# A change to a kernel

A Trainium2 kernel in raw Bass. Each change is traced through the code before it is run; then its result is given, and at the end why.

## The inputs

From the reference program:

~~~python
D_MODEL = 1024
BATCH = 1
SEQ = 512
DEPTH = 1
DEC_BATCH = 8
DEC_SEQ = 1
PAST_LEN = 4096
PAGE_SIZE = 128
RET_HEADS = 4
RET_QK_DIM = D_MODEL // 16
RET_V_DIM = D_MODEL // 8
RET_WIDTH = RET_HEADS * RET_V_DIM
CHUNK = 128
ROPE_BASE = 10000.0
POOL_WINDOWS = (2, 4, 8, 16)
POOL_GROUPS = len(POOL_WINDOWS)
POOL_WIDTH = D_MODEL - RET_WIDTH
POOL_GROUP_DIM = POOL_WIDTH // POOL_GROUPS
POOL_BUF = max(POOL_WINDOWS) - 1
Q_W = RET_HEADS * RET_QK_DIM
K_W = RET_HEADS * RET_QK_DIM
V_W = RET_WIDTH
G_W = RET_WIDTH
IN_WIDTH = Q_W + K_W + V_W + G_W + POOL_WIDTH
SPLITS = [Q_W, Q_W + K_W, Q_W + K_W + V_W, Q_W + K_W + V_W + G_W]
MIX_WIDTH = RET_WIDTH + POOL_WIDTH
N_EXPERTS = 64
TOP_K = 8
N_EXPERT_GROUPS = 8
TOP_GROUPS = 4
EXPERT_DIM = D_MODEL // 4
SHARED_DIM = EXPERT_DIM
ROUTE_SCALE = 2.5
MOE_BLOCK = 1024
EPS = 1e-6
kernel_name = 'hybrid_retention_pool_moe_step'
_drawn_inputs = setup_inputs
def setup_inputs(seed: int = 0) -> dict:
    key = jax.random.key(seed)
    ks = jax.random.split(key, 28)
    f32 = jnp.float32
    def nrm(k, shape, scale):
        return jax.random.normal(k, shape, f32) * scale
    return {
        'x_prompt': nrm(ks[0], (BATCH, SEQ, D_MODEL), 1.0),
        'x_sample': nrm(ks[1], (DEC_BATCH, DEC_SEQ, D_MODEL), 1.0),
        'c_prompt': nrm(ks[2], (BATCH, D_MODEL), 1.0),
        'c_sample': nrm(ks[3], (DEC_BATCH, D_MODEL), 1.0),
        'state_ret': nrm(ks[4], (DEPTH, DEC_BATCH, RET_HEADS, RET_QK_DIM, RET_V_DIM), 1.0),
        'state_pool': nrm(ks[5], (DEPTH, DEC_BATCH, POOL_BUF, POOL_WIDTH), 1.0),
        'norm1': 1.0 + nrm(ks[6], (DEPTH, D_MODEL), 0.02),
        'norm2': 1.0 + nrm(ks[7], (DEPTH, D_MODEL), 0.02),
        'norm_f': 1.0 + nrm(ks[8], (D_MODEL,), 0.02),
        'w_ada': nrm(ks[9], (DEPTH, D_MODEL, 6 * D_MODEL), 0.02),
        'b_ada': nrm(ks[10], (DEPTH, 6 * D_MODEL), 0.02),
        'w_in': nrm(ks[11], (DEPTH, D_MODEL, IN_WIDTH), D_MODEL ** -0.5),
        'w_out': nrm(ks[12], (DEPTH, MIX_WIDTH, D_MODEL), MIX_WIDTH ** -0.5),
        'w_pool': nrm(ks[13], (DEPTH, POOL_GROUPS, POOL_GROUP_DIM, POOL_GROUP_DIM), POOL_GROUP_DIM ** -0.5),
        'pool_scale': 1.0 + nrm(ks[14], (DEPTH, POOL_WIDTH), 0.1),
        'w_router': nrm(ks[15], (DEPTH, D_MODEL, N_EXPERTS), D_MODEL ** -0.5),
        'router_bias': nrm(ks[16], (DEPTH, N_EXPERTS), 0.01),
        'w_exp_gate': nrm(ks[17], (DEPTH, N_EXPERTS, D_MODEL, EXPERT_DIM), D_MODEL ** -0.5),
        'w_exp_up': nrm(ks[18], (DEPTH, N_EXPERTS, D_MODEL, EXPERT_DIM), D_MODEL ** -0.5),
        'w_exp_down': nrm(ks[19], (DEPTH, N_EXPERTS, EXPERT_DIM, D_MODEL), EXPERT_DIM ** -0.5),
        'w_sh_gate': nrm(ks[20], (DEPTH, D_MODEL, SHARED_DIM), D_MODEL ** -0.5),
        'w_sh_up': nrm(ks[21], (DEPTH, D_MODEL, SHARED_DIM), D_MODEL ** -0.5),
        'w_sh_down': nrm(ks[22], (DEPTH, SHARED_DIM, D_MODEL), SHARED_DIM ** -0.5),
    }
def setup_inputs(seed=0):
    import zlib
    import numpy as np
    out = dict(_drawn_inputs(seed))
    spreads = {}
    factors = {}
    for name, (base, spread) in spreads.items():
        noise = np.random.default_rng([zlib.crc32(name.encode()), seed]).standard_normal(out[name].shape)
        drawn = base * np.exp(spread * noise) if base else spread * noise
        out[name] = __import__('jax').numpy.asarray(drawn.astype(out[name].dtype))
    for name, factor in factors.items():
        out[name] = (out[name] * factor).astype(out[name].dtype)
    return out
~~~

## The kernel

This version passes the check below. Parts that the changes do not touch are left out, as marked.

~~~python
from contextlib import ExitStack
import numpy as np
import concourse.bass as bass
from concourse import mybir
F32 = mybir.dt.float32
BF16 = mybir.dt.bfloat16
I32 = mybir.dt.int32
ALU = mybir.AluOpType
ACT = mybir.ActivationFunctionType
AX_X = mybir.AxisListType.X
ds = bass.ds
P = 128
D = 1024
KD = D // P
SEQ = 512
NS = 8
NTOK = SEQ + NS
NT = 5
# ... lines 19 to 25 left out
PAD = 16
NE = 64
EF = 256
EPS = 1e-6
NCH = 12
# ... lines 31 to 169 left out
    put("before", np.tile((np.arange(8)[None, :] < np.arange(8)[:, None]).reshape(1, 64), (P, 1)))
# ... lines 171 to 185 left out
    def __init__(self, eng, sem, start=0):
        self.eng, self.sem, self.start, self.n = eng, sem, start, 0
# ... lines 188 to 195 left out
def build(nc, I, O):
    ctx = ExitStack()
    with ctx:
        def sem(name):
            return ctx.enter_context(nc.semaphore(name))
        arena = ctx.enter_context(nc.sbuf_tensor("arena", [P, ARENA], F32))
# ... lines 202 to 222 left out
        mod = view(mod_at, (6 * D,))
        bcA_at, bcB_at, bcG_at = place(D), place(D), place(D)
        bcA, bcB, bcG = (view(a, (D,)) for a in (bcA_at, bcB_at, bcG_at))
# ... lines 226 to 229 left out
        M = place(4 * NTOK + 4 * (PAD + NTOK) + 4 * NTOK + 8 * NTOK)
# ... lines 231 to 233 left out
        def const(name, n=None, rows=P):
            n = C_SIZES[name] if n is None else n
            at = CST + C_AT[name]
            if name in LATE:
                at = LATE_AT + C_AT[name] - C_W
            return arena[0:rows, at:at + n]
# ... lines 240 to 250 left out
        gT = view(M, (4, NTOK))
        uT = view(M + 4 * NTOK, (4, PAD + NTOK))
        pT = view(M + 4 * NTOK + 4 * (PAD + NTOK), (4, NTOK))
        catT = view(M + 8 * NTOK + 4 * (PAD + NTOK), (8, NTOK))
        xg = view(M, (2, D))
# ... lines 256 to 312 left out
        scores = view(small_route, (NT, NE))
# ... lines 314 to 357 left out
        tablef = view(bcA_at, (2, NITEM), rows=1)
        g2_sample = bcB[0:NS, :]
# ... lines 360 to 365 stand in the diff
        s_ada, s_bada = [sem(f"ada_in{i}") for i in range(4)], sem("ada_bias_in")
        s_wgu, s_wqkv, s_wout = sem("w_gu_in"), sem("w_qkv_in"), sem("w_out_in")
# ... lines 368 to 370 left out
        s_adam, s_modv = sem("ada_products"), sem("mod_rows")
        s_ssq, s_var, s_std = sem("x_squares"), sem("x_var"), sem("x_std")
        s_bcm, s_bcs = sem("broadcast_products"), sem("broadcast_in_sbuf")
        s_hb, s_hTm, s_hTs = sem("h_rows"), sem("hT_done"), sem("hT_in_sbuf")
        s_gum, s_gsig, s_gv, s_uv = sem("gu_products"), sem("g_sigmoid"), sem("g_silu"), sem("u_in_sbuf")
        s_qkvm, s_vs, s_rot, s_kd = sem("qkv_products"), sem("v_in_sbuf"), sem("qk_rotated"), sem("k_decayed")
# ... lines 377 to 387 stand in the diff
        s_h2, s_h2T, s_h2Ts = sem("h2_rows_made"), sem("h2T_done"), sem("h2T_in_sbuf")
        s_rm, s_scr, s_msk, s_posm = sem("router_products"), sem("scores"), sem("chosen"), sem("slot_sums")
# ... lines 390 to 401 left out
        s_x3, s_fs, s_fv, s_fsd, s_out = (sem(n) for n in ("x3", "x3_squares", "x3_var", "x3_std", "out_rows"))
# ... lines 403 to 409 stand in the diff
            n = int(np.prod(dims))
            v = bank[i][0:rows, 0:n]
            if len(dims) == 2:
                v = v.rearrange("p (a b) -> p a b", b=dims[1])
            elif len(dims) == 3:
                v = v.rearrange("p (a b c) -> p a b c", b=dims[1], c=dims[2])
            return v
        def wait_y_free(eng, n, before):
            if before is not None:
# ... lines 419 to 426 stand in the diff
            return mod[0:rows, n * D:(n + 1) * D]
# ... lines 428 to 430 left out
        def _(sp):
# ... lines 432 to 440 left out
            sp.dma_start(mod[0:9, :], I["b_ada"][0].partition_broadcast(9)).then_inc(s_bada, 16)
            sp.dma_start(nrm[:, 0, :], I["norm1"][0].partition_broadcast(9)).then_inc(s_nrm, 16)
            sp.dma_start(nrm[:, 1, :], I["norm2"][0].partition_broadcast(9)).then_inc(s_nrm, 16)
# ... lines 444 to 465 left out
            sp.wait_ge(s_modv, 6)
# ... lines 467 to 473 left out
            sp.wait_ge(s_gum, 16)
# ... lines 475 to 484 stand in the diff
            sp.wait_ge(s_stv, 16)
# ... lines 486 to 491 left out
            sp.wait_ge(s_pc, 8)
            sp.dma_start(w_rt, I["w_router"][0].rearrange("(p k) e -> p k e", k=KD)).then_inc(s_rt, 16)
            for a in range(2):
                dst = O["ret_s"][0].rearrange("s (a b) d v -> a b d s v", b=2)
                for b in range(2):
                    sp.dma_start(dst[a, b], S0[64 * b:64 * b + 64, :, a, :]).then_inc(s_store, 16)
# ... lines 498 to 502 left out
            sp.wait_ge(s_cat, NT)
# ... lines 504 to 512 left out
            def load_gate_up(e, q):
                for i in range(2):
                    sp.dma_start(gu_w[q][:, i].unsqueeze(1), eg[i][:, ds(e, 1)]).then_inc(s_guw[q], 16)
            def load_down(e, q):
                sp.dma_start(dn_w[q].unsqueeze(1), ed[:, ds(e, 1)]).then_inc(s_dnw[q], 16)
# ... lines 518 to 523 left out
            sp.wait_ge(s_wo, NT)
            for n in range(2):
# ... lines 526 to 535 stand in the diff
            early = [expert(LOADS[n][0]) for n in (3, 4)]
            store_shared(2)
# ... lines 538 to 554 left out
            sp.dma_start(bcA, I["norm_f"].partition_broadcast(P)).then_inc(s_nf, 16)
# ... lines 556 to 574 left out
            for i, t in enumerate(END_ORDER):
                sp.wait_ge(s_out, i + 1)
                dst = O["y_p"][0, t * P:(t + 1) * P, :] if t < 4 else O["y_s"].rearrange("b s d -> (b s) d")
                sp.dma_start(dst, yin[0:ROWS[t], t, :]).then_inc(s_ost, 16)
# ... lines 579 to 582 left out
        def _(pool):
# ... lines 584 to 587 left out
            ins.then_inc(s_pad, 1)
# ... lines 589 to 591 left out
            pool.wait_ge(s_pad, 1)
# ... lines 593 to 595 left out
            for g, w in enumerate(POOL_W):
# ... lines 597 to 604 left out
                last.then_inc(s_pool, 1)
                pool.wait_ge(s_pool, g + 1)
# ... lines 607 to 615 stand in the diff
            pool.dma_start(sums[NTOK + 512:2 * NTOK, :], xg[0:NS, 0, :]).then_inc(s_zst, 16)
            pool.wait_ge(s_sca, 16)
# ... lines 618 to 620 left out
            def gather(w, par):
# ... lines 622 to 627 left out
                pool.indirect_dma_start(out=xg[:, par, :], out_offset=None, in_=h2_dram,
# ... lines 629 to 665 left out
        def _(pe):
            mm = pe.matmul
# ... lines 668 to 674 left out
            def ada_rows(c):
                pe.wait_ge(s_ada[c % 4], 16 * (c // 4 + 1))
                if c >= 2:
                    pe.wait_ge(s_modv, c if c >= 10 else c - 1)
                for h in range(2):
                    for j in range(4):
                        k = 2 * j + h
                        ins = mm(bank[ADA_BANK[c]][32 * j:32 * j + 9, :], csT[:, k, :], ada[c][:, k, :],
                                 start=(h == 0), stop=(h == 1), tile_position=(0, 32 * j))
                ins.then_inc(s_adam, 1)
            def sample_product(b, left, right, n, k, last):
                for j in range(4):
                    ins = mm(bank[b][32 * j:32 * j + NS, 0:n], left, right[:, k, j * n:(j + 1) * n],
                             start=(k == 0), stop=(k == last), tile_position=(0, 32 * j))
# ... lines 689 to 697 stand in the diff
            pe.wait_ge(s_modv, 2)
            broadcast(1, 0)
            ada_rows(3)
            pe.wait_ge(s_modv, 4)
            broadcast(0, 1)
            def transposes(src, rows, banks, done):
                sv = src.rearrange("p (q k) -> p k q", k=KD)
                for k in range(KD):
                    b = bv(banks[k // 4], 4, rows)
# ... lines 707 to 713 left out
            pe.wait_ge(s_bcs, 4)
# ... lines 715 to 729 left out
            def qkv(t, part):
                if part == 0:
                    if t == 0:
                        pe.wait_ge(s_wqkv, 16)
                        pe.wait_ge(s_uv, 8)
                        pe.wait_ge(s_bcs, 4)
                    if t >= 2:
                        pe.wait_ge(s_rot, t - 1)
                        pe.wait_ge(s_vs, t - 1)
                b = 2 * (t % 2)
                R = ROWS[t]
                for k in (2 * part, 2 * part + 1):
                    if t == 4:
                        ins = sample_product(b, hT[:, k, tcols(4)], w_qkv, 256, k, KD - 1)
                    for f in range(2 if t < 4 else 0):
                        ins = mm(bank[b + f][0:R, :], hT[:, k, tcols(t)], w_qkv[:, k, f * 512:(f + 1) * 512],
                                 start=(k == 0), stop=(k == KD - 1))
                if part == 3:
                    ins.then_inc(s_qkvm, 1)
            def qk_transposes(t):
# ... lines 750 to 756 stand in the diff
                for j in range(4):
                    ins = pe.transpose(b[:, j, :], qk_sb[0:R, t % 2, j * P:(j + 1) * P], ident[0:R, 0:R])
                ins.then_inc(s_qkT, 1)
            def retention_scores(t):
                pe.wait_ge(s_kTs, t + 1)
                pe.wait_ge(s_qTz, t + 1)
                pe.wait_ge(s_ul, 1)
                for h in range(H):
                    ins = mm(bank[5][:, h * P:(h + 1) * P], kT[:, h // 2, :], qTz[:, h, :], start=True, stop=True)
                ins.then_inc(s_scm, 1)
            def retention_out(t):
                pe.wait_ge(s_sc, t + 1)
                pe.wait_ge(s_vs, t + 1)
                pe.wait_ge(s_qTd, t + 1)
                if t >= 1:
                    pe.wait_ge(s_stv, 4 * t)
                    pe.wait_ge(s_on, t)
                for h in range(H):
                    o = bank[6][:, h * P:(h + 1) * P]
                    mm(o, scT[:, h, :], v_sb[:, t % 2, h * P:(h + 1) * P], start=True, stop=(t == 0))
                    if t >= 1:
                        ins = mm(o, qTd[:, h, :], St[:, h // 2, :], start=False, stop=True)
                pe.wait_ge(s_kd, t + 1)
                pe.wait_ge(s_p8s, 1)
                for a in range(2):
                    ins = mm(bank[7][:, a * 256:(a + 1) * 256], kd[:, a * P:(a + 1) * P],
                             v_sb[:, t % 2, a * 256:(a + 1) * 256], start=True, stop=True)
                ins.then_inc(s_o, 1)
            def o_transposes(t):
                R = ROWS[t]
                pe.wait_ge(s_on, t + 1)
                if t == 4:
# ... lines 789 to 795 stand in the diff
            qkv(0, 0)
            for g in range(4):
# ... lines 798 to 802 left out
            for part in range(1, 4):
                qkv(0, part)
            pe.wait_ge(s_p8, 1)
            pe.wait_ge(s_modv, 10)
            b = bv(7, 4, NS)
# ... lines 808 to 810 left out
            def outer(i):
                a, s4 = i // 2, i % 2
                if i == 0:
                    pe.wait_ge(s_k8, 1)
                    pe.wait_ge(s_rot, 5)
                    pe.wait_ge(s_vs, 5)
# ... lines 817 to 819 left out
                for j in range(4):
                    for b in range(2):
                        h = 2 * a + b
                        ins = mm(bank[4 + i % 2][64 * b:64 * b + 64, j * P:(j + 1) * P],
                                 kd8[:, 4 * s4 + j, h * 64:(h + 1) * 64], v_sb[0:NS, 0, h * P:(h + 1) * P],
                                 start=True, stop=True, tile_position=(0, 64 * b))
                ins.then_inc(s_outer, 1)
# ... lines 827 to 833 stand in the diff
                                 start=(s == 0), stop=(s == NS - 1), tile_position=(0, 32 * h))
                ins.then_inc(s_o, 1)
            def pool_product(i):
                g, f = i // 2, i % 2
                if i == 0:
                    pe.wait_ge(s_p8s, 1)
# ... lines 840 to 877 stand in the diff
                R = ROWS[t]
                if t >= 2:
                    pe.wait_ge(s_x2, 2 * (t - 1))
                for k in range(KD):
                    if t == 4:
                        ins = sample_product(b, catT[:, k, tcols(4)], w_out, 256, k, KD - 1)
                    for f in range(2 if t < 4 else 0):
                        ins = mm(bank[b + f][0:R, :], catT[:, k, tcols(t)], w_out[:, k, f * 512:(f + 1) * 512],
                                 start=(k == 0), stop=(k == KD - 1))
                ins.then_inc(s_wo, 1)
            def h2_tile(t):
                R = ROWS[t]
                pe.wait_ge(s_h2, t + 1)
                if t >= 1:
# ... lines 892 to 900 stand in the diff
                    pe.wait_ge(s_rt, 16)
                    pe.wait_ge(s_on, 5)
                for k in range(KD):
                    ins = mm(bank[6 if t < 3 else 7][0:ROWS[t], t * NE:(t + 1) * NE], hT[:, k, tcols(t)], w_rt[:, k, :],
                             start=(k == 0), stop=(k == KD - 1))
# ... lines 906 to 912 stand in the diff
            out_tile(1)
# ... lines 914 to 919 left out
            o_transposes(4)
            pe.wait_ge(s_cat, NT)
# ... lines 922 to 926 left out
            def gate_up(xT, cols, gb, part):
                out = bv(gb, 2, EF)
                for k in range(4 * part, 4 * part + 4):
                    for c, m, q in cols:
                        ins = mm(out[c:c + m], xT[:, k, c:c + m], gu_w[q][:, :, k, :],
# ... lines 932 to 960 left out
            def shared_gu(n, part):
                if part == 0:
                    pe.wait_ge(s_h2Ts, n + 1)
                    if n == 0:
                        pe.wait_ge(s_shw, 48)
                        pe.wait_ge(s_x2, 8)
                    if n >= 2:
                        pe.wait_ge(s_a, n - 1)
                if n < 4:
                    gate_up(hT[:, :, tcols(n)], [(0, P, 2)], n % 2, part)
                    return
                for k in range(4 * part, 4 * part + 4):
                    for j in range(4):
                        ins = mm(bank[0][32 * j:32 * j + NS, 0:P], hT[:, k, tcols(4)],
# ... lines 975 to 982 left out
            h2_tile(4)
# ... lines 984 to 991 stand in the diff
            down(0, [(0, P, 2)], 0)
# ... lines 993 to 995 left out
            for t in range(NT):
                for j in range(t + 1):
                    ins = mm(bank[7][:, t * NE:(t + 1) * NE], ones16 if j < t else tri16, msk[:, j, :],
                             start=(j == 0), stop=(j == t))
            for t in range(NT):
                mm(bank[7][0:NE, 320:321], msk[:, t, :], ones16[:, 0:1], start=(t == 0), stop=(t == NT - 1))
            for t in range(NT):
                ins = mm(bank[7][0:NE, 321:385], ones16[:, 0:NE], msk[:, t, :], start=(t == 0), stop=(t == NT - 1))
            ins.then_inc(s_posm, 1)
            shared_gu(2, 0)
# ... lines 1006 to 1012 stand in the diff
                pe.wait_ge(s_ovx, 1)
                pe.wait_ge(s_erank, 1)
                mm(bank[4][0:NE, 385:386], const("tri", NE, rows=NE), cnt[:, 1:2], start=True, stop=True).then_inc(s_ovm, 1)
            def listed_rows():
                pe.wait_ge(s_ovw, 1)
                at, NO = 8 + NE, NITEM - 4
                mm(bank[4][0:1, at:at + NO], const("ecol", rows=NE), ov_w[:, 0, :], start=True, stop=True)
                mm(bank[4][0:1, at + NO:at + 2 * NO], const("ones", 1, rows=NE), ov_w[:, 1, :], start=True, stop=True)
                mm(bank[4][0:1, at + 2 * NO:at + 2 * NO + 1], cnt[:, 1:2], const("ones", 1, rows=NE),
                   start=True, stop=True).then_inc(s_tm, 1)
            def select(w, par, tiles):
# ... lines 1024 to 1026 left out
                for c, m, g in tiles:
                    for t in range(NT):
                        ins = mm(bank[7][c:c + m, 0:6], sel[par][:, t, c:c + m], info[par][g][:, t, :],
# ... lines 1030 to 1099 left out
        def _(act):
            A = nc.scalar.activation
            ch = Chain(act, s_ap)
            act.wait_ge(s_c, 32)
            A(c_sg, c_sb, ACT.Sigmoid).then_inc(s_sig_c, 1)
            act.wait_ge(s_csT, 1)
            A(csT.rearrange("p k c -> p (k c)"), bank[0][:, 0:72], ACT.Copy).then_inc(s_csTs, 1)
# ... lines 1107 to 1113 stand in the diff
                act.wait_ge(s_x[t], 16)
                A(hT.rearrange("p k n -> p (k n)")[0:ROWS[t], 0:D], x_sb[0:ROWS[t], t, :], ACT.Square,
# ... lines 1116 to 1118 left out
            A(rstd[:, 0:NT], rstd[:, 0:NT], ACT.Sqrt).then_inc(s_std, 1)
            broadcast_copies(1, bcB)
            def hT_copies(R, t, done, dm, banks=(4, 5)):
                act.wait_ge(dm, t + 1)
                for i in range(2):
                    ins = A(hT[:, 4 * i:4 * i + 4, tcols(t)], bv(banks[i], 4, R), ACT.Copy)
# ... lines 1125 to 1127 left out
            for i in range(16):
# ... lines 1129 to 1131 left out
                if n < 4:
                    A(gT[:, n, f * HALF:(f + 1) * HALF], b, ACT.Sigmoid).then_inc(s_gsig, 1)
                else:
                    A(uT[:, n - 4, PAD + f * HALF:PAD + (f + 1) * HALF], b, ACT.Copy).then_inc(s_uv, 1)
            def v_copy(t):
                R = ROWS[t]
                act.wait_ge(s_qkvm, t + 1)
                if t >= 2:
                    act.wait_ge(s_o, t - 1)
                if t == 4:
                    ch.do(A(v_sb[0:NS, 0, 0:256], bank[0][64:64 + NS, 0:256], ACT.Copy))
                    A(v_sb[0:NS, 0, 256:512], bank[0][96:96 + NS, 0:256], ACT.Copy).then_inc(s_vs, 1)
                    return
                A(v_sb[0:R, t % 2, :], bank[2 * (t % 2) + 1][0:R, :], ACT.Copy).then_inc(s_vs, 1)
            def qkT_copies(t):
# ... lines 1147 to 1153 left out
                ch.do(A(qz[0:64, :, 0, 0:R], b[0:64, 0:2, :], ACT.Copy))
                A(qz[64:128, :, 1, 0:R], b[64:128, 0:2, :], ACT.Copy).then_inc(s_qTz, 1)
                A(kT[:, :, 0:R], b[:, 2:4, :], ACT.Copy).then_inc(s_kTs, 1)
            act.wait_ge(s_u8m, 1)
            A(u8, bank[4][0:NS, :], ACT.Copy).then_inc(s_u8, 1)
            act.wait_ge(s_ulm, 1)
            A(hb[0:BUF, 1, 0:512], bank[5][0:BUF, :], ACT.Copy).then_inc(s_ul, 1)
            act.wait_ge(s_zero_q, 1)
            v_copy(0)
            act.wait_ge(s_p8m, 1)
            A(pT[:, :, SEQ:NTOK], bv(7, 4, NS), ACT.Copy).then_inc(s_p8s, 1)
            def pool_copy(i):
                g, f = i // 2, i % 2
                if i == 0:
                    act.wait_ge(s_wpool, 32)
                    act.wait_ge(s_pool, 4)
                act.wait_ge(s_pm, i + 1)
                A(catT[:, 4 + g, f * HALF:(f + 1) * HALF], bank[POOL_BANKS[i]][:, 0:HALF], ACT.Copy,
# ... lines 1172 to 1193 stand in the diff
            A(ones16, const("ones"), ACT.Copy)
            A(tri16, const("tri"), ACT.Copy).then_inc(s_ones, 1)
            for t in range(NT):
                R = ROWS[t]
                act.wait_ge(s_x2, 2 * t + 2)
                A(squares[0:R, :], x_sb[0:R, t, :], ACT.Square, accum_out=ss[0:R, t:t + 1]).then_inc(s_ssq2, 1)
                act.wait_ge(s_var2, t + 1)
                A(rstd[0:R, t:t + 1], rstd[0:R, t:t + 1], ACT.Sqrt).then_inc(s_std2, 1)
                if t == 1:
                    act.wait_ge(s_lv, 5)
# ... lines 1204 to 1210 stand in the diff
            def gate_sigmoid(n, R, par):
                act.wait_ge(s_gm, n + 1)
                if not (isinstance(n, int) and n < 2):
                    act.wait_ge(s_a, n - 1)
                if R == NS:
                    ch.do(A(act_sg[0:NS, par, 0:P], bank[par][0:NS, 0:P], ACT.Sigmoid))
                    A(act_sg[0:NS, par, P:EF], bank[par][32:32 + NS, 0:P], ACT.Sigmoid).then_inc(s_sg, 1)
                    return
                A(act_sg[0:R, par, :], bank[par][0:R, 0:EF], ACT.Sigmoid).then_inc(s_sg, 1)
            def aT_copy(n, R, par):
# ... lines 1221 to 1223 left out
                A(aT[:, par, :, 0:R], bank[6][:, 0:256].rearrange("p (k r) -> p k r", k=2)[:, :, 0:R],
                  ACT.Copy).then_inc(s_aTs, 1)
            def y_copy(n, R, par, before=None):
                act.wait_ge(s_dm, n + 1)
                wait_y_free(act, n, before)
                if R == NS:
                    ch.do(A(Y[0:NS, par, 0:256], bank[2][0:NS, 0:256], ACT.Copy))
                    A(Y[0:NS, par, 256:512], bank[2][32:32 + NS, 0:256], ACT.Copy).then_inc(s_ya, 1)
                    return
                A(Y[0:R, par, 0:512], bank[2][0:R, :], ACT.Copy).then_inc(s_ya, 1)
            def xT_copy(w, par):
# ... lines 1235 to 1237 left out
                for i in range(2):
                    ins = A(xgT[par][:, 4 * i:4 * i + 4, :], bv(4 + i, 4, P), ACT.Copy)
                    if i == 1:
                        ins.then_inc(s_xTs, 1)
            gate_sigmoid(0, P, 0)
# ... lines 1243 to 1249 stand in the diff
            aT_copy(1, P, 1)
            y_copy(1, P, 1)
# ... lines 1252 to 1269 left out
            for w in range(1, N_ST):
                item(w, w % 2)
                for r, q, before in LOADS:
                    if before is not None and before == w - 1:
                        e = act.value_load(erank[0:1, r:r + 1], min_val=0, max_val=NE - 1)
                        act.wait_ge(s_dm, NT + w)
                        act.dma_start(dn_w[q].unsqueeze(1), ed[:, ds(e, 1)]).then_inc(s_dnw[q], 16)
# ... lines 1277 to 1283 left out
            for i, t in enumerate(END_ORDER):
                R = ROWS[t]
                act.wait_ge(s_x3, i + 1)
                A(squares_end[0:R, :], x_sb[0:R, t, :], ACT.Square, accum_out=ss[0:R, t:t + 1]).then_inc(s_fs, 1)
                act.wait_ge(s_fv, i + 1)
                A(rstd[0:R, t:t + 1], rstd[0:R, t:t + 1], ACT.Sqrt).then_inc(s_fsd, 1)
        @blk.vector
        def _(dve):
# ... lines 1292 to 1294 left out
            V.memset(ss, 1.0).then_inc(s_init, 1)
# ... lines 1296 to 1299 left out
            def add_ada(c):
# ... lines 1301 to 1310 left out
                ins.then_inc(s_modv, 1)
            def variance(cols, squares_done, n, var_done, std_done, m):
                dve.wait_ge(squares_done, n)
                TS(rstd[:, cols], ss[:, cols], 1.0 / D, EPS, ALU.mult, ALU.add).then_inc(var_done, 1)
# ... lines 1315 to 1319 left out
            def h_rows(t, scale, shift, done, shift_broadcast=None):
# ... lines 1321 to 1323 left out
                if shift_broadcast is not None:
                    dve.wait_ge(s_bcs, shift_broadcast)
                TT(hb[0:R, t % 2, :], hb[0:R, t % 2, :], shift, ALU.add).then_inc(done, 1)
            dve.wait_ge(s_bcs, 2)
            dve.wait_ge(s_modv, 4)
# ... lines 1329 to 1346 left out
            V.memset(St, 0.0).then_inc(s_zero_q, 1)
            dve.wait_ge(s_zero_q, 1)
            def rotate(t):
# ... lines 1350 to 1370 left out
                if t < 4:
                    dve.wait_ge(s_rot, t + 1)
                    TT(kd.rearrange("p (h d) -> p h d", h=H), qk_sb[:, t % 2, 256:512].rearrange("p (h d) -> p h d", h=H),
                       const("kdec").unsqueeze(2).broadcast_to([P, H, QK]), ALU.mult).then_inc(s_kd, 1)
# ... lines 1375 to 1383 left out
            def o_norm_end(t):
# ... lines 1385 to 1389 left out
                for h in range(H):
                    ins = TS(on[0:R, h * P:(h + 1) * P], bank[6][0:R, h * P:(h + 1) * P], mv[0:R, h, 0:1], lrs[0:R, h:h + 1],
                             ALU.subtract, ALU.mult)
                    ch.do(ins) if h < 3 else ins.then_inc(s_on, 1)
# ... lines 1394 to 1400 stand in the diff
            for g, w in enumerate(POOL_W):
                c = slice(g * P, (g + 1) * P)
                ins = STT(out=psum8[:, c], in0=psum8[:, c], scalar=1.0 / w, in1=u8[:, c], op0=ALU.mult, op1=ALU.subtract)
                ch.do(ins) if g < 3 else ins.then_inc(s_p8, 1)
# ... lines 1405 to 1407 left out
            for t in range(4):
# ... lines 1409 to 1411 left out
                TT(qTd.rearrange("p (a b) i -> p a b i", b=2), qTz.rearrange("p (a b) i -> p a b i", b=2),
                   qdec.unsqueeze(2).broadcast_to([P, 2, 2, P]), ALU.mult).then_inc(s_qTd, 1)
                dve.wait_ge(s_scm, t + 1)
                TT(scT, bv(5, 4, P), dmat, ALU.mult).then_inc(s_sc, 1)
                if t == 3:
                    rotate(4)
                    dve.wait_ge(s_rot, 5)
                    dve.wait_ge(s_pool, 4)
                    TT(kd8, qk_sb[0:NS, 0, 256:512].unsqueeze(1).broadcast_to([NS, NS, 256]),
                       ident[0:NS, 0:NS].unsqueeze(2).broadcast_to([NS, NS, 256]), ALU.mult).then_inc(s_k8, 1)
                dve.wait_ge(s_o, t + 1)
                o_norm_start(t)
                if t >= 1:
                    dve.wait_ge(s_stv, 4 * t)
                for a in range(2):
                    for b in range(2):
                        r = slice(64 * b, 64 * b + 64)
                        STT(out=St[r, a, :], in0=St[r, a, :], scalar=gam[r, 0, a:a + 1],
                            in1=bank[7][r, a * 256 + b * P:a * 256 + (b + 1) * P], op0=ALU.mult, op1=ALU.add).then_inc(s_stv, 1)
# ... lines 1431 to 1437 stand in the diff
            def sample_states(which):
                dve.wait_ge(s_state, 64)
                for i in which:
# ... lines 1441 to 1443 left out
                    STT(out=s_new, in0=s_new, scalar=gam[:, 1, a:a + 1], in1=bv(4 + i % 2, 4, P),
                        op0=ALU.mult, op1=ALU.add).then_inc(s_snew, 1)
            def sample_norm():
# ... lines 1447 to 1451 left out
                ch.link(V.reciprocal(lrs[:, 0:1], lrs[:, 0:1]))
                dve.wait_ge(s_oT, 4)
                TS(on[:, 0:P], bank[6][:, 0:P], mv[:, 0, 0:1], lrs[:, 0:1], ALU.subtract, ALU.mult).then_inc(s_on, 1)
# ... lines 1455 to 1463 stand in the diff
            for t in range(NT):
                R = ROWS[t]
                dve.wait_ge(s_wo, t + 1)
                g1 = bcG if t < 4 else seg(2, NS)
# ... lines 1468 to 1474 left out
                for f in range(2):
                    c = slice(f * 512, (f + 1) * 512)
                    TT(x_sb[0:R, t, c], x_sb[0:R, t, c], wo_g[0:R, f, :], ALU.add).then_inc(s_x2, 1)
                variance(slice(t, t + 1), s_ssq2, t + 1, s_var2, s_std2, t + 1)
                ch.link(V.reciprocal(rstd[:, t:t + 1], rstd[:, t:t + 1]))
                if t >= 2:
                    dve.wait_ge(s_h2T, t - 1)
# ... lines 1482 to 1487 stand in the diff
                    add_ada(11)
                    sample_norm()
            dve.wait_ge(s_modv, NCH)
            dve.wait_ge(s_h2, NT)
            V.tensor_copy(g2_sample, seg(5, NS)).then_inc(s_g2s, 1)
# ... lines 1493 to 1554 left out
            TT(msk, rep, const("rowok").unsqueeze(2).broadcast_to([P, NT, NE]), ALU.mult).then_inc(s_msk, 1)
# ... lines 1556 to 1573 left out
            TS(perm, const("iota", NE, rows=NE), cnt[:, 4:5], None, ALU.is_equal).then_inc(s_perm, 1)
# ... lines 1575 to 1694 left out
            with dve.Fori(1, trips + 1) as i:
# ... lines 1696 to 1698 left out
                    item(w, j, 2)
                    choose_listed(w + 3, 1 - j, i * 4 + (2 + 2 * j))
# ... lines 1701 to 1707 stand in the diff
                y = yin[0:R, t, :]
                if t in END_DIRECT:
                    dve.wait_ge(s_yin[t], 16)
                    ch.link(TT(y, y, yin2[0:R, END_DIRECT.index(t), :], ALU.add))
                ch.link(TT(y, y, bcG if t < 4 else g2_sample, ALU.mult))
# ... lines 1713 to 1715 left out
            for i, t in enumerate(END_ORDER):
# ... lines 1717 to 1722 left out
                STT(out=yin[0:R, t, :], in0=x_sb[0:R, t, :], scalar=rstd[0:R, t:t + 1], in1=bcA[0:R, :],
# ... lines 1724 to 1729 left out
def kernel(**inputs):
# ... lines 1731 to 1733 left out
    arrays, I, O = {}, {}, {}
# ... lines 1735 to 1739 left out
        I[name] = nc.dram_tensor(f"in_{name}", a.shape, mybir.dt.from_np(a.dtype), kind="ExternalInput").ap()
    for name, shape in _OUTS.items():
        O[name] = nc.dram_tensor(f"out_{name}", shape, F32, kind="ExternalOutput").ap()
# ... lines 1743 to 1745 left out
~~~

## The check

Each version is built for the chip and then run in the instruction-level simulator with its race detector on. The run must end, and the outputs must be finite and agree with the reference within bounds. A version can fail by a data race, a semaphore race, a deadlock, NaN or inf, wrong values, a read of memory that it has not written, or a refusal by the build. The simulator fills memory that was never written with NaN and refuses most reads of bytes that still belong to an earlier tile.

## Change 1, to the kernel above

~~~diff
--- before.py
+++ after.py
@@ -360,6 +360,7 @@
         bank = [ctx.enter_context(nc.psum_tensor(f"bank{i}", [P, 512], F32)) for i in range(8)]
         h2_dram = nc.dram_tensor("h2_rows", (NTOK, D), F32).ap()
         sums = nc.dram_tensor("moe_sums", (2 * NTOK, D), F32).ap()
+        mod_dram = nc.dram_tensor("mod_row", (6 * D,), F32).ap()
         s_consts, s_ones = sem("other_constants_in"), sem("ones_made")
         s_const, s_c, s_nrm = sem("const_in"), sem("c_in"), sem("norms_in")
         s_x = [sem(f"x{t}_in") for t in range(NT)]
@@ -377,11 +378,11 @@
         s_qkT, s_kTs, s_qTz, s_qTd = sem("qkT_done"), sem("kT_in_sbuf"), sem("qT_in_sbuf"), sem("qT_decayed")
         s_scm, s_sc, s_o, s_stv = sem("scores_done"), sem("scores_decayed"), sem("o_done"), sem("state_updated")
         s_lv, s_ls, s_on, s_oT, s_cat = sem("o_var"), sem("o_std"), sem("o_normed"), sem("oT_done"), sem("cat_o")
-        s_pad, s_pool, s_pm, s_pc = sem("pads"), sem("pooled"), sem("pool_products"), sem("cat_p")
+        s_pad, s_pool, s_pm, s_pc = sem("pool_cleared"), sem("pooled"), sem("pool_products"), sem("cat_p")
         s_u8m, s_u8, s_ulm, s_ul = sem("u8_done"), sem("u8_in_sbuf"), sem("u_last_done"), sem("u_last_in_sbuf")
         s_p8, s_p8m, s_p8s = sem("p8_rows"), sem("p8T_done"), sem("p8T_in_sbuf")
         s_k8, s_qm, s_outer, s_snew = sem("k_spread"), sem("q_spread"), sem("outer_products"), sem("sample_states")
-        s_zero = sem("zeros")
+        s_mst, s_bcd = sem("mod_rows_stored"), sem("mod_broadcast_in")
         s_hbst = sem("pool_rows_stored")
         s_store, s_h2st = sem("stores"), [sem(f"h2_rows_stored{i}") for i in range(2)]
         s_wo, s_x2, s_ssq2, s_var2, s_std2 = sem("out_products"), sem("x2"), sem("x2_squares"), sem("x2_var"), sem("x2_std")
@@ -403,7 +404,7 @@
         s_ost = sem("out_stored")
         s_dp, s_dl, s_de = sem("vector_steps"), sem("vector_loop_steps"), sem("vector_end_steps")
         s_ap, s_pp = sem("scalar_steps"), sem("pool_steps")
-        s_init, s_zero_q, s_rzero = sem("sums_set"), sem("q_zeros"), sem("scores_set")
+        s_init, s_zero_q = sem("sums_set"), sem("q_zeros")
         def tcols(t):
             return slice(t * P, t * P + ROWS[t])
         def bv(i, *dims, rows=P):
@@ -419,8 +420,8 @@
                 eng.wait_ge(s_sca, before * 16 + 16)
             elif n >= 2:
                 eng.wait_ge(s_ysh[n % 2], 16 * ((n - 2) // 2 + 1))
-        POOL_BANKS = (1, 1, 1, 2, 5, 1, 2, 5)
-        POOL_FREE = (0, 1, 2, 0, 0, 3, 4, 5)
+        POOL_BANKS = (1, 3, 1, 3, 2, 1, 3, 2)
+        POOL_FREE = (0, 0, 1, 2, 0, 3, 4, 5)
         H1_BANKS = ((4, 5), (6, 0))
         ADA_BANK = (1, 2, 1, 2, 3, 7, 3, 7, 3, 7, 7, 7)
         def seg(n, rows):
@@ -475,10 +476,20 @@
             sp.dma_start(w_pool, I["w_pool"][0].rearrange("g c d -> c g d")).then_inc(s_wpool, 16)
             with nc.allow_non_contiguous_dma(reason="512 numbers, once"):
                 sp.dma_start(pscale, I["pool_scale"][0].rearrange("(g p) -> p g", p=P)).then_inc(s_wpool, 16)
+            def store_mod_row(a, b):
+                sp.dma_start(mod_dram[a * D:b * D].unsqueeze(0), mod[NS:NS + 1, a * D:b * D]).then_inc(s_mst, 16)
+            def load_mod_row(n, dst):
+                sp.dma_start(dst, mod_dram[n * D:(n + 1) * D].partition_broadcast(P)).then_inc(s_bcd, 16)
+            sp.wait_ge(s_modv, 10)
+            store_mod_row(2, 5)
             sp.wait_ge(s_u8, 1)
             sp.dma_start(O["pool_s"][0, :, BUF - 1, :], u8).then_inc(s_hbst, 16)
             sp.wait_ge(s_ul, 1)
             sp.dma_start(O["pool_p"][0, 0], hb[0:BUF, 1, 0:512]).then_inc(s_hbst, 16)
+            sp.wait_ge(s_p8, 1)
+            sp.wait_ge(s_mst, 16)
+            for n, dst in ((2, bcG), (4, bcA), (3, bcB)):
+                load_mod_row(n, dst)
             sp.wait_ge(s_qkvm, NT)
             sp.dma_start(w_out, I["w_out"][0].rearrange("(k p) n -> p k n", p=P)).then_inc(s_wout, 16)
             load_ada(10)
@@ -526,10 +537,14 @@
                 load_gate_up(n, FIRST_SLOTS[n])
                 load_down(n, FIRST_SLOTS[n])
             sp.wait_ge(s_h2, NT)
-            sp.wait_ge(s_bcs, 12)
+            sp.wait_ge(s_modv, NCH)
+            store_mod_row(5, 6)
             sp.wait_ge(s_g2s, 1)
+            sp.wait_ge(s_mst, 32)
             load_gate_up(2, FIRST_SLOTS[2])
             load_down(2, FIRST_SLOTS[2])
+            sp.wait_ge(s_x2, 2 * NT)
+            load_mod_row(5, bcG)
             store_shared(0)
             store_shared(1)
             sp.wait_ge(s_erank, 1)
@@ -607,9 +622,9 @@
             pool.wait_ge(s_wo, NT)
             pool.wait_ge(s_x2, 2 * NT)
             pool.wait_ge(s_ssq2, NT)
-            pool.memset(xg, 0.0).then_inc(s_zero, 1)
+            pool.memset(xg, 0.0).then_inc(s_pad, 1)
             pool.dma_start(rbias, I["router_bias"][0].partition_broadcast(P)).then_inc(s_sca, 16)
-            pool.wait_ge(s_zero, 1)
+            pool.wait_ge(s_pad, 2)
             for i in range(2):
                 at = NTOK + 256 * i
                 pool.dma_start(sums[at:at + 256, :].rearrange("(p a) d -> p a d", a=2), xg).then_inc(s_zst, 16)
@@ -689,9 +704,9 @@
                 return ins
             def broadcast(n, i):
                 for f in range(2):
-                    if 0 < i < 5:
+                    if i > 0:
                         pe.wait_ge(s_bcs, 2 * (i - 1) + f + 1)
-                    mm(bank[(3, 7)[f] if i < 5 else 4 + f][:, :], const("psel", rows=9), seg(n, 9)[:, f * 512:(f + 1) * 512],
+                    mm(bank[(3, 7)[f]][:, :], const("psel", rows=9), seg(n, 9)[:, f * 512:(f + 1) * 512],
                        start=True, stop=True).then_inc(s_bcm, 1)
             for c in range(3):
                 ada_rows(c)
@@ -750,7 +765,7 @@
                 R = ROWS[t]
                 pe.wait_ge(s_rot, t + 1)
                 if t >= 1:
-                    pe.wait_ge(s_cat, t)
+                    pe.wait_ge(s_cat, min(t, 3))
                 else:
                     pe.wait_ge(s_u8, 1)
                 b = bv(4, 4, R)
@@ -789,7 +804,7 @@
                     pe.wait_ge(s_h2Ts, 1)
                     pe.transpose(bank[4][:, 0:P], on[:, 0:P], ident).then_inc(s_oT, 1)
                     return
-                b = bv(4, 4, R)
+                b = bv(6 if t == 3 else 4, 4, R)
                 for h in range(H):
                     ins = pe.transpose(b[:, h, :], on[0:R, h * P:(h + 1) * P], ident[0:R, 0:R])
                 ins.then_inc(s_oT, 1)
@@ -827,7 +842,7 @@
             def sample_out():
                 pe.wait_ge(s_snew, 4)
                 pe.wait_ge(s_qm, 1)
-                pe.wait_ge(s_on, 4)
+                pe.wait_ge(s_cat, 4)
                 for s in range(NS):
                     for h in range(H):
                         ins = mm(bank[6][32 * h:32 * h + NS, 0:P], qTm[:, h, s * 8:(s + 1) * 8], S0[:, s, h // 2, :],
@@ -840,38 +855,35 @@
                     pe.wait_ge(s_pool, 4)
                     pe.wait_ge(s_wpool, 32)
                     pe.wait_ge(s_vs, 3)
-                if i == 3:
+                if i == 1:
+                    pe.wait_ge(s_vs, 4)
+                if i == 4:
                     pe.wait_ge(s_rot, 4)
-                    pe.wait_ge(s_vs, 4)
-                    pe.wait_ge(s_sc, 4)
                 if POOL_FREE[i]:
                     pe.wait_ge(s_pc, POOL_FREE[i])
                 mm(bank[POOL_BANKS[i]][:, 0:HALF], w_pool[:, g, :], pT[:, g, f * HALF:(f + 1) * HALF],
                    start=True, stop=True).then_inc(s_pm, 1)
-            for t in range(4):
+            for t in range(3):
                 qkv(t + 1, 0)
-                if t == 3:
-                    pool_product(0)
                 qk_transposes(t)
                 qkv(t + 1, 1)
-                if t == 3:
-                    pool_product(1)
                 retention_scores(t)
                 qkv(t + 1, 2)
-                if t == 3:
-                    qkv(4, 3)
-                    pool_product(2)
                 retention_out(t)
-                if t < 3:
-                    qkv(t + 1, 3)
-                    o_transposes(t)
+                qkv(t + 1, 3)
+                if t == 2:
+                    qkv(4, 0)
+                    qkv(4, 1)
+                o_transposes(t)
+            qkv(4, 2)
+            qkv(4, 3)
+            qk_transposes(3)
+            for i in range(3):
+                pool_product(i)
+            retention_scores(3)
             for i in range(3, 8):
                 pool_product(i)
-            pe.wait_ge(s_stv, 16)
-            broadcast(2, 2)
-            broadcast(4, 3)
-            o_transposes(3)
-            broadcast(3, 4)
+            retention_out(3)
             qk_transposes(4)
             def out_tile(t):
                 b = 2 * ((t + 1) % 2)
@@ -892,9 +904,7 @@
                     pe.wait_ge(s_h2Ts, t)
                 transposes(hb[0:R, t % 2, :], R, (4, 5), s_h2T)
             pe.wait_ge(s_pc, 8)
-            pe.wait_ge(s_bcs, 10)
-            pe.wait_ge(s_wout, 16)
-            pe.wait_ge(s_cat, 4)
+            pe.wait_ge(s_cat, 3)
             def router(t):
                 pe.wait_ge(s_h2Ts, t + 1)
                 if t == 0:
@@ -906,7 +916,9 @@
                 ins.then_inc(s_rm, 1)
             outer(0)
             outer(1)
+            pe.wait_ge(s_wout, 16)
             out_tile(0)
+            o_transposes(3)
             ada_rows(10)
             outer(2)
             outer(3)
@@ -984,8 +996,6 @@
             router(3)
             shared_gu(1, 0)
             router(4)
-            pe.wait_ge(s_modv, NCH)
-            broadcast(5, 5)
             pe.wait_ge(s_scr, 1)
             a_transposes(0, ROWS[0], 0)
             pe.wait_ge(s_x2, 10)
@@ -1006,7 +1016,7 @@
             a_transposes(1, ROWS[1], 1)
             down(1, [(0, P, 2)], 1)
             pe.wait_ge(s_perm, 1)
-            pe.wait_ge(s_bcs, 12)
+            pe.wait_ge(s_h2Ts, NT)
             mm(bank[4][0:1, 8:8 + NE], const("ecol", rows=NE), perm, start=True, stop=True).then_inc(s_erm, 1)
             shared_gu(2, 1)
             def listed_before():
@@ -1107,7 +1117,7 @@
             def broadcast_copies(i, dst):
                 for f in range(2):
                     act.wait_ge(s_bcm, 2 * i + f + 1)
-                    A(dst[:, f * 512:(f + 1) * 512], bank[(3, 7)[f] if i < 5 else 4 + f][:, :], ACT.Copy).then_inc(s_bcs, 1)
+                    A(dst[:, f * 512:(f + 1) * 512], bank[(3, 7)[f]][:, :], ACT.Copy).then_inc(s_bcs, 1)
             broadcast_copies(0, bcA)
             act.wait_ge(s_init, 1)
             for t in range(NT):
@@ -1172,22 +1182,14 @@
                   scale=pscale[:, g:g + 1]).then_inc(s_pc, 1)
             for t in range(4):
                 if t == 3:
-                    pool_copy(0)
+                    v_copy(4)
                 qkT_copies(t)
-                if t == 3:
-                    pool_copy(1)
-                    v_copy(4)
-                    pool_copy(2)
+                for i in range(8 if t == 3 else 0):
+                    pool_copy(i)
                 act.wait_ge(s_lv, t + 1)
                 A(lrs, lrs, ACT.Sqrt).then_inc(s_ls, 1)
                 if t < 3:
                     v_copy(t + 1)
-            for i in range(3, 8):
-                pool_copy(i)
-            act.wait_ge(s_p8, 1)
-            broadcast_copies(2, bcG)
-            broadcast_copies(3, bcA)
-            broadcast_copies(4, bcB)
             qkT_copies(4)
             act.wait_ge(s_rot, 5)
             act.wait_ge(s_consts, 16)
@@ -1204,7 +1206,6 @@
                     A(lrs[:, 0:1], lrs[:, 0:1], ACT.Sqrt).then_inc(s_ls, 1)
                 if t >= 1:
                     hT_copies(ROWS[t - 1], t - 1, s_h2Ts, s_h2T)
-            act.wait_ge(s_rzero, 1)
             act.wait_ge(s_rm, 3)
             A(scores[:, 0:3, :].rearrange("p t e -> p (t e)"), bank[6][:, 0:3 * NE], ACT.Sigmoid).then_inc(s_scr, 1)
             hT_copies(NS, 4, s_h2Ts, s_h2T)
@@ -1243,7 +1244,6 @@
             act.wait_ge(s_rm, NT)
             for t in (3, 4):
                 A(scores[0:ROWS[t], t, :], bank[7][0:ROWS[t], t * NE:(t + 1) * NE], ACT.Sigmoid).then_inc(s_scr, 1)
-            broadcast_copies(5, bcG)
             aT_copy(0, P, 0)
             y_copy(0, P, 0)
             gate_sigmoid(1, P, 1)
@@ -1394,7 +1394,7 @@
             def gate_o(t):
                 R = ROWS[t]
                 dve.wait_ge(s_oT, t + 1)
-                TT(catT[:, 0:4, tcols(t)], bv(4, 4, R), gT[:, :, tcols(t)], ALU.mult).then_inc(s_cat, 1)
+                TT(catT[:, 0:4, tcols(t)], bv(6 if t == 3 else 4, 4, R), gT[:, :, tcols(t)], ALU.mult).then_inc(s_cat, 1)
             dve.wait_ge(s_u8, 1)
             ch.settle()
             ch.link(TT(psum8, psum8, u8, ALU.add))
@@ -1431,7 +1431,7 @@
                 o_norm_end(t)
                 if t < 3:
                     rotate(t + 1)
-                gate_o(t)
+                    gate_o(t)
             dve.wait_ge(s_qTz, 5)
             TT(qTm.rearrange("p h (s m) -> p h s m", m=8), qTz[:, :, 0:NS].unsqueeze(2).broadcast_to([P, H, 8, 8]),
                const("eye8").rearrange("p (s m) -> p s m", m=8).unsqueeze(1).broadcast_to([P, H, 8, 8]), ALU.mult).then_inc(s_qm, 1)
@@ -1455,9 +1455,9 @@
                 dve.wait_ge(s_oT, 5)
                 TT(catT[:, 0:4, tcols(4)], bv(4, 4, 32)[:, :, 0:NS], gT[:, :, tcols(4)], ALU.mult).then_inc(s_cat, 1)
                 dve.wait_ge(s_cat, NT)
-                V.memset(scores, 0.0).then_inc(s_rzero, 1)
+                V.memset(scores, 0.0)
             sample_states((0, 1))
-            dve.wait_ge(s_bcs, 10)
+            dve.wait_ge(s_bcd, 48)
             dve.wait_ge(s_modv, 10)
             dve.wait_ge(s_pm, 8)
             dve.wait_ge(s_hbst, 32)
@@ -1482,6 +1482,7 @@
                     dve.wait_ge(s_h2st[t % 2], 16 * (t // 2))
                 h_rows(t, bcA if t < 4 else seg(4, NS), bcB if t < 4 else seg(3, NS), s_h2)
                 if t == 0:
+                    gate_o(3)
                     add_ada(10)
                     sample_states((2, 3))
                 if t == 1:
@@ -1701,7 +1702,7 @@
                 assert loop[0].n == DVE_STEPS, loop[0].n
             y_copy(trips * 2 + (NT + N_ST - 1), P, 0, trips * 2 + (N_ST - 2))
             ch = Chain(dve, s_de)
-            dve.wait_ge(s_bcs, 12)
+            dve.wait_ge(s_bcd, 64)
             def x3_rows(t):
                 R = ROWS[t]
                 dve.wait_ge(s_y2[t], 16)
~~~

### Trace

1. The hunks, in order.
   - `mod_dram` is added in DRAM. Semaphores `s_zero` and `s_rzero` go, `s_mst` and `s_bcd` come, and `s_pad` is renamed.
   - `POOL_BANKS` and `POOL_FREE` change (banks 1, 2, 3).
   - SP stores row 8 of `mod`, segments 2 to 4, and loads them into `bcG`, `bcA`, `bcB`. Later it stores segment 5 and loads it into `bcG`.
   - Pool counts its second clear on `s_pad`.
   - PE `broadcast` uses only banks 3 and 7. `qk_transposes` waits on `min(t, 3)`. `o_transposes(3)` uses bank 6. `sample_out` waits `s_cat` 4.
   - The PE retention and pool order is rewritten, and the last three broadcasts are dropped. `s_wout` is waited for after two outers, and `o_transposes(3)` follows `out_tile(0)`. `broadcast(5, 5)` goes, and the `erank` product waits `s_h2Ts`.
   - ACT runs `v_copy(4)`, `qkT_copies(3)`, then eight pool copies. Its broadcast copies 2 to 5 and the `s_rzero` wait go.
   - DVE moves `gate_o(3)` into the t=0 output iteration. The `scores` memset loses its increment. The waits become `s_bcd` 48 and 64.

2. Are the right numbers stored? Chunks are 512 wide, so segments 2, 3, 4 are chunks 4 to 9, complete at `s_modv` 10. `seg(n, NS)` serves the eight sample rows, so the prompt is row 8, which is `mod[NS:NS + 1, ...]`. The source is [1, 3072] and the destination `mod_dram[2D:5D].unsqueeze(0)` is [1, 3072]. Loads 2, 4, 3 go to `bcG`, `bcA`, `bcB`, matching `g1 = bcG` and `h_rows(t, bcA, ..., bcB)`. Segment 5 is stored after `s_modv` NCH=12. The values match the old broadcasts.

3. Is the DRAM read ordered after the DRAM write? The Trainium skill's DMA page says two DMAs on one queue are not ordered and the completion semaphore must be waited for. `sp.wait_ge(s_mst, 16)` stands before the loads with one store issued. `s_mst` 32 stands before load 5. On `s_bcd`, three loads are in flight and the first waiter asks for 48, their full sum. The fourth is issued after `s_x2` 10, which DVE reaches only past its own wait on 48. No wait can be met by foreign increments.

4. Can the loads overwrite `bcA` or `bcB` while norm1 reads them? SP waits `s_p8` 1. DVE issues that increment after all first `h_rows`, and its queue is strict FIFO. `bcG` is now written much earlier than before, during retention. Could a retention buffer or `psum8` share those bytes? The views at lines 226 to 229 and 256 to 312 are left out, so nothing printed shows an overlap. For the final load, the last `bcG` reads feed the x2 additions, closed by `sp.wait_ge(s_x2, 2 * NT)`.

5. Does SP hang? The new `s_modv` 10 wait stands before `load_ada(10)`. In the old code `s_qkvm` NT was waited for before `load_ada(10)`, and PE passes `s_modv` 10 before qkv(1), so chunks up to 9 never needed anything after this point. The w_pool load precedes the new waits. `s_p8` needs only work before retention.

6. Pool banks by hand.
   - i=0: bank 1, last read by `v_copy(2)`, `s_vs` 3.
   - i=1: bank 3, read by `v_copy(3)`, `s_vs` 4.
   - i=2: bank 1 after copy 0, needs `s_pc` 1 and has 1.
   - i=3: bank 3 after copy 1, has 2.
   - i=4: bank 2 was read by `rotate(3)`, `s_rot` 4.
   - i=5: bank 1 after copy 2, has 3.
   - i=6: bank 3 after copy 3, has 4.
   - i=7: bank 2 after copy 4, has 5.

   All are exact. Bank 5 is no longer used by them, so scores(3) may sit between.

7. The qkv order. At t=2 PE runs qkv(3,3), then qkv(4,0), which waits `s_rot` 3 and `s_vs` 3. Both come from the t=1 trips of DVE and ACT, so they are reachable. qkv(4) writes only bank 0, which `rotate(2)` read. `s_qkvm` still rises 4 then 5. `v_copy(4)` waits `s_qkvm` 5 and `s_o` 3. retention_out(2) precedes qkv(4,3) on PE, and the ACT square root for t=2 is already issued, so `s_on` 3 can arrive. No cycle appears.

8. The tail of retention. PE: qk_transposes(3) needs `s_cat` 3, given by `gate_o(2)`. ACT then copies, and scores(3) waits `s_kTs` and `s_qTz` 4. Products 3 to 7 need only ACT's consecutive pool copies. retention_out(3) needs `s_sc` 4, which follows scores(3). qk_transposes(4) rewrites bank 4, whose tile 3 was copied before scores(3) started.

9. Bank 6. retention_out(3) writes it, `o_norm_end(3)` reads it to `s_on` 4, and `o_transposes(3)` waits `t + 1` = 4. `gate_o(3)` reads it and makes `s_cat` 4, and `sample_out` waits 4. The router waits `s_on` 5. Each hand-over is closed.

10. Bank 7 lost its `s_stv` 16 wait. `ada_rows(10)` writes bank 7 after `o_transposes(3)`, which waited `s_on` 4. On DVE the four state updates reading bank 7 precede `o_norm_end(3)`, so FIFO completion covers them. Banks 2 and 3 for `out_tile(0)` are closed by `s_pc` 8.

11. Could DVE and PE block each other at t=0? DVE `sample_states((0, 1))` needs outers 0 and 1, issued before the `s_wout` wait. Then `s_wo` 1 comes from `out_tile(0)`, and `gate_o(3)` needs `s_oT` 4 from the next PE block, which depends only on `s_on` 4. `add_ada(10)` follows, as does `ada_rows(10)` on PE. The orders agree. `out_tile(3)` needs `s_cat` 4. Its place in lines 914 to 926 is left out, but `sample_out` takes that wait on PE.

12. Is the `scores` memset ordered with ACT's sigmoid? It runs in the t=1 iteration. ACT's loop waits `s_x2` up to 10, incremented by later DVE instructions, before writing `scores`. VectorE is strict FIFO and the increments fire at completion. DVE's own later read comes after `s_scr`, so it is ordered through ACT as well. The DVE page's warning concerns adjacent operations with no semaphore, which this is not.

13. Do removed DVE waits leave gaps? `s_bcs` 10 also implied the pool copies. `s_wo` 1 now implies `s_pc` 8 through PE. The erank product writes bank 4, last read by `hT_copies(NS, 4)`, closed by `s_h2Ts` NT. Slot `FIRST_SLOTS[2]` may cover `mod`, and `s_mst` 32 plus `s_g2s` close both reads.

14. Pool: `s_pad` is 1 after the first clear, and `pool.wait_ge(s_pad, 2)` needs the memset of `xg`. Lines 589 to 591 are left out; the printed increments are two. `xg` overlays `gT`, and `s_wo` NT is waited for first.

15. Every printed hand-over closes. The riskiest new access is SP's early load into `bcG`, `bcA`, `bcB`, closed for the printed readers by `sp.wait_ge(s_p8, 1)`. What remains is an unseen overlay of those bytes. The forecast is a pass.

Verdict before the run: it passes the check (chance of passing: 80 in 100).

### Result

The version passed the check. It also gave the right result on a Trainium2 chip.

## Why change 1 passed

A near version failed with a data race:

~~~text
RaceCondition: Single-core race (core 0)
READ(arena) without proper synchronization with prior op WRITE(arena) which is DVE instruction #224, but this READ is only synchronized with DVE instructions through #223.
Prior Instruction I-7993 : DVE Memset wait:S[oT_done]>=5 out=[dt.float32@arena_set+26141:[[53200, 128], [1, 320]]] mode=Const constant=0 
Current Instruction I-7994 : DVE TensorTensor out=[dt.float32@arena_set+30909:[[53200, 128], [520, 4], [1, 8]]] in=[dt.float32@bank4_set:[[512, 128], [32, 4], [1, 8]], dt.float32@arena_set+24605:[[53200, 128], [520, 4], [1, 8]]] op=AluOpType.mult  update:S[cat_o]++1
~~~

From that version to this one:

~~~diff
--- before.py
+++ after.py
@@ -1207,5 +1207,4 @@
                 if t >= 1:
                     hT_copies(ROWS[t - 1], t - 1, s_h2Ts, s_h2T)
-            act.wait_ge(s_cat, NT)
             act.wait_ge(s_rm, 3)
             A(scores[:, 0:3, :].rearrange("p t e -> p (t e)"), bank[6][:, 0:3 * NE], ACT.Sigmoid).then_inc(s_scr, 1)
@@ -1455,6 +1454,7 @@
                 TS(on[:, 0:P], bank[6][:, 0:P], mv[:, 0, 0:1], lrs[:, 0:1], ALU.subtract, ALU.mult).then_inc(s_on, 1)
                 dve.wait_ge(s_oT, 5)
+                TT(catT[:, 0:4, tcols(4)], bv(4, 4, 32)[:, :, 0:NS], gT[:, :, tcols(4)], ALU.mult).then_inc(s_cat, 1)
+                dve.wait_ge(s_cat, NT)
                 V.memset(scores, 0.0)
-                TT(catT[:, 0:4, tcols(4)], bv(4, 4, 32)[:, :, 0:NS], gT[:, :, tcols(4)], ALU.mult).then_inc(s_cat, 1)
             sample_states((0, 1))
             dve.wait_ge(s_bcd, 48)
~~~

The easiest place to break was `V.memset(scores, 0.0)`, because `scores` shares bytes with `gT`. The message gives the memset 26141 to 26460. The sample gate read of `gT` starts at 24605 and steps 520 for four heads, so head 3 lies at 26165 to 26172, inside that range. From `gT = view(M, (4, NTOK))`, M is 24093, and `gate_o(3)`, now moved later, reads head 3 at 26037 to 26164, which also overlaps.

In this version the `TT` that reads `gT[:, :, tcols(4)]` comes first and increments `s_cat`. `dve.wait_ge(s_cat, NT)` then holds the memset until all five gate products are complete, `gate_o(3)` from the t=0 trip included.

The near version put the memset before that `TT`, with no wait between. Its message names exactly this pair: DVE instruction #224 unsynchronised with the next read. There the order was also wrong: the memset zeroes the head 3 gates of the eight samples before they are used (values not run).

The rule in the message is that a DVE read needs synchronisation with the prior DVE write. The Vector engine page agrees that same-engine program order does not make a read after write safe. The fix for the order comes from the code.

The trace in hindsight. The deciding place was step 12, which tested the memset only against ACT's sigmoid and DVE's later read of `scores`. It never asked what the memset overwrites, nor quoted `dve.wait_ge(s_cat, NT)`. Steps 6 to 11 recount correctly and close the bank and queue risks that the reorder made.

Step 4 rested on left-out views for `bcG`, step 11 on the unseen place of `out_tile(3)`, step 13 on unseen slots and bank users, step 14 on left-out lines. The pass shows that none of these fails in the simulator, and the correct chip result agrees. Step 15 named the early `bcG` load as the riskiest access; the near version's fault was elsewhere.

To carry over. When a clear or a gate product moves on VectorE, check which other views share the cleared bytes, and that a wait that covers the last reader (or, where both are on one engine, an explicit drain) stands between that reader and the clear.
